# A change to a kernel

A Trainium2 kernel in Tile. Each change is traced through the code before it is run; then its result is given, and at the end why.

## The inputs

From the reference program:

~~~python
D_MODEL = 2048
BATCH = 1
SEQ = 256
DEPTH = 1
FOX_HEAD_DIM = 128
FOX_WIDTH = D_MODEL // 2
FOX_HEADS = FOX_WIDTH // FOX_HEAD_DIM
RWKV_HEAD_DIM = 64
RWKV_WIDTH = D_MODEL // 2
RWKV_HEADS = RWKV_WIDTH // RWKV_HEAD_DIM
DECAY_LORA = max(32, int(round(D_MODEL ** 0.5 * 1.8 / 32)) * 32)
AAA_LORA = max(32, int(round(D_MODEL ** 0.5 * 1.8 / 32)) * 32)
Q_BLOCK = 128
RMS_EPS = 1e-6
GN_EPS = 64e-5
L2_EPS = 1e-12
FOX_SIZES = (FOX_WIDTH, FOX_WIDTH, FOX_WIDTH, FOX_WIDTH, FOX_HEADS)
RWKV_SIZES = (RWKV_WIDTH, RWKV_WIDTH, RWKV_WIDTH, RWKV_WIDTH, DECAY_LORA, AAA_LORA)
FOX_COLS = sum(FOX_SIZES)
RWKV_COLS = sum(RWKV_SIZES)
IN_COLS = FOX_COLS + RWKV_COLS + 2 * D_MODEL
CHUNK = 64
EPS = 1e-6
CONV_WIDTH = 1024
CONV_K = 3
MLA_HEADS = 16
Q_LORA = 512
KV_LORA = 512
QK_NOPE = 128
QK_ROPE = 64
V_HEAD = 128
MLA_WIDTH = MLA_HEADS * V_HEAD
ROPE_THETA = 10000.0
MEM_TOKENS = 256
MEM_HEADS = 4
MEM_HEAD_DIM = 256
MEM_WIDTH = MEM_HEADS * MEM_HEAD_DIM
def setup_inputs(seed=0):
    out = dict(first_inputs(seed))
    for name, value in second_inputs(seed + 1).items():
        if name != "x":
            out[name + "_2"] = value
    return out
def setup_inputs(seed=0):
    import zlib
    import numpy as np
    out = dict(_drawn_inputs(seed))
    spreads = {}
    factors = {'rwkv_w2': 8.0,
     'rwkv_a0': 5.337,
     'rwkv_k_k': 4.762,
     'rwkv_k_a': 3.73,
     'rwkv_r_k': 4.365,
     'rwkv_ln_w': 4.186,
     'rwkv_ln_b': 8.0,
     'norm_g_2': 4.478,
     'mla_q_norm_g_2': 40.998,
     'mla_kv_norm_g_2': 50.559,
     'mla_qn_nope_g_2': 40.382,
     'mla_qn_rope_g_2': 58.968,
     'mla_kn_nope_g_2': 48.071,
     'mla_kn_rope_g_2': 61.665,
     'mem_norm_g_2': 36.639,
     'mem_qn_g_2': 42.091,
     'mem_kn_g_2': 46.526}
    for name, (base, spread) in spreads.items():
        noise = np.random.default_rng([zlib.crc32(name.encode()), seed]).standard_normal(out[name].shape)
        drawn = base * np.exp(spread * noise) if base else spread * noise
        out[name] = __import__('jax').numpy.asarray(drawn.astype(out[name].dtype))
    for name, factor in factors.items():
        out[name] = (out[name] * factor).astype(out[name].dtype)
    return out
~~~

## The kernel

This version passes the check below. Parts that the changes do not touch are left out, as marked.

~~~python
import math
from contextlib import ExitStack
import numpy as np
import concourse.bass as bass
import concourse.tile as tile
from concourse import mybir
from concourse._compat import with_exitstack
F32 = mybir.dt.float32
F32R = mybir.dt.float32r
I32 = mybir.dt.int32
AF = mybir.ActivationFunctionType
ALU = mybir.AluOpType
AX = mybir.AxisListType
PSUM = bass.MemoryType.PSUM
DRAM = bass.MemoryType.DRAM
NEG = -1.0e30
def _tiles(start, n):
    return [[(start + 128 * i, 128)] for i in range(n)]
def weight_groups():
    g = []
    def add(name, src, k, tiles, tm=False):
        g.append({"name": name, "src": src, "kt": k // 128, "tiles": tiles, "tm": tm})
# ... lines 23 to 50 left out
    def conv(b):
        for i, nm in enumerate(("cg", "cu", "cz", "cb")):
            add(f"{nm}{b}", w, 2048, _tiles((0, 2048, 3072, 1024)[i] + 512 * b, 4), tm=True)
    def heads(h):
        if h % 2 == 0:
            add(f"qr{h // 2}", "w_uq_2", 512,
                [[(192 * (8 * (h // 2) + 2 * i + e) + 128, 64) for e in range(2)] for i in range(4)], tm=True)
        add(f"qn{h}", "w_uq_2", 512, [[(192 * (4 * h + i), 128)] for i in range(4)], tm=True)
        add(f"kn{h}", "w_ukv_2", 512, [[(256 * (4 * h + i), 128)] for i in range(4)], tm=True)
        add(f"kv{h}", "w_ukv_2", 512, [[(256 * (4 * h + i) + 128, 128)] for i in range(4)], tm=True)
    def gated(gate, start, proj, src, k, j):
        add(f"{gate}{j}", w, 2048, _tiles(start + 512 * j, 4), tm=True)
        add(f"{proj}{j}", src, k, _tiles(512 * j, 4), tm=True)
# ... lines 64 to 109 left out
PARAMS = [
# ... lines 111 to 115 left out
PCOL = {}
# ... lines 117 to 120 left out
NPAR = _o
def pack_params(inp):
    def flat(n):
        return np.asarray(inp[n]).reshape(-1)
    mix = flat("rwkv_shift_mix")
    zeros = np.zeros(128, np.float32)
    def padded(v):
        return np.concatenate([v, zeros[:128 - len(v)]])
    fb = np.zeros(128, np.float32)
    fb[96:104] = flat("fox_forget_bias")
    v = {
# ... lines 132 to 137 left out
        "qr_g": np.tile(flat("mla_qn_rope_g_2"), 2), "kn_g": flat("mla_kn_nope_g_2"),
        "kr_g": np.tile(flat("mla_kn_rope_g_2"), 2), "mem_g": flat("mem_norm_g_2"),
# ... lines 140 to 145 left out
CONSTS = [("ident", 128), ("invf", 1), ("sgn", 1), ("rmask", 128), ("cmask", 256)]
CCOL = {}
# ... lines 148 to 151 left out
NCON = _o
NCON2 = CCOL["rmask"][0]
def make_consts():
# ... lines 155 to 162 left out
    v = {
        "ident": np.eye(128), "rmask": rmask * 1.0, "cmask": np.concatenate([np.zeros((128, 128)), causal], 1),
        "invf": np.tile(inv, 4)[:, None], "sgn": np.where(s < 32, -1.0, 1.0)[:, None]
# ... lines 166 to 170 left out
SELS = [("e64", 224), ("e128", 224), ("blk", 128), ("cen", 128), ("row", 8)]
SCOL = {}
# ... lines 173 to 176 left out
NSEL = _o
def make_selectors():
    p = np.arange(128)
    x = np.arange(224) - 96
    e64 = x[None, :] // 16 == p[:, None] // 64
    e128 = np.tile(x // 32 == 0, (128, 1))
    blk = (p[:, None] // 64) == (p[None, :] // 64)
    row = (p[:, None] % 32 == np.arange(8)[None, :]) & (p[:, None] < 64)
    return np.concatenate([e64, e128, blk, np.eye(128) - blk / 64.0, row], 1).astype(np.float32)
@with_exitstack
def hybrid_kernel(ctx: ExitStack, tc: tile.TileContext, io, out):
    nc = tc.nc
    TE, ACT, DVE, POOL = nc.tensor, nc.scalar, nc.vector, nc.gpsimd
    clock = {"pe": 0.0, "dve": 0.0, "act": 0.0}
    def fsz(ap):
        n = 1
        for s in ap.shape[1:]:
            n *= s
        return n
    def tt(o, a, b, op):
        clock["dve"] += CD + fsz(o) / 960.0
        DVE.tensor_tensor(out=o, in0=a, in1=b, op=op)
    def mul(o, a, b):
        tt(o, a, b, ALU.mult)
    def add(o, a, b):
        tt(o, a, b, ALU.add)
    def sub(o, a, b):
        tt(o, a, b, ALU.subtract)
    def ts(o, a, s1, op0, s2=None, op1=None):
        clock["dve"] += CD + fsz(o) / 1920.0
        if op1 is None:
            DVE.tensor_scalar(out=o, in0=a, scalar1=s1, scalar2=None, op0=op0)
        else:
            DVE.tensor_scalar(out=o, in0=a, scalar1=s1, scalar2=s2, op0=op0, op1=op1)
    def stt(o, a, s, b, op0, op1):
        clock["dve"] += CD + fsz(o) / 960.0
        DVE.scalar_tensor_tensor(out=o, in0=a, scalar=s, in1=b, op0=op0, op1=op1)
    def vcopy(o, a):
        clock["dve"] += CD + fsz(o) / 1920.0
        DVE.tensor_copy(o, a)
    def red(o, a, op):
        clock["dve"] += CD + fsz(a) / 960.0
        DVE.tensor_reduce(out=o, in_=a, axis=AX.X, op=op)
    def act(o, a, f, scale=1.0, bias=None, accum=None):
        clock["act"] += CA + fsz(o) / 1200.0
        kw = {}
        if bias is not None:
            kw["bias"] = bias
        if accum is not None:
            kw["accum_out"] = accum
        ACT.activation(out=o, in_=a, func=f, scale=scale, **kw)
    def acopy(o, a, scale=1.0):
        act(o, a, AF.Copy, scale=scale)
    def mm(o, l, r, start=True, stop=True):
        n = fsz(o)
        clock["pe"] += max(PEF + n / 2400.0, 0.109) if l.dtype == F32R else max(n / 600.0, fsz(l) / 1200.0)
        TE.matmul(o, lhsT=l, rhs=r, start=start, stop=stop)
    cpool = ctx.enter_context(tc.tile_pool(name="const", bufs=1))
    wpool = ctx.enter_context(tc.tile_pool(name="wts", bufs=4))
    apool = ctx.enter_context(tc.tile_pool(name="acts", bufs=NA4))
    spool = ctx.enter_context(tc.tile_pool(name="small", bufs=NB1))
    gpool = ctx.enter_context(tc.tile_pool(name="gps", bufs=5, space=PSUM))
    ppool = ctx.enter_context(tc.tile_pool(name="sps", bufs=3, space=PSUM))
    dpool = ctx.enter_context(tc.tile_pool(name="scr", bufs=1, space=DRAM))
    serial = [0]
    def nm(s):
        serial[0] += 1
        return f"{s}_{serial[0]}"
    def a4(name, dt=F32):
        return apool.tile([128, 4, 256], dt, name=nm(name), tag="a4")
    def b1(name, dt=F32, shape=(128, 256)):
        return spool.tile(list(shape), dt, name=nm(name), tag="b1")
    def b2(name, dt=F32):
        return spool.tile([128, 512], dt, name=nm(name), tag="b2", bufs=NB2)
    def ev(name, n=256):
        return spool.tile([128, 512], F32, name=nm(name), tag="ev", bufs=2)[:, :n]
    def tiny(name, n):
        return spool.tile([128, n], F32, name=nm(name), tag="tiny", bufs=8)
    def bank(name):
        return ppool.tile([128, 512], F32, name=nm(name), tag="s")
    par = cpool.tile([128, NPAR], F32, name="par")
    con = cpool.tile([128, NCON2], F32, name="con")
    con1 = cpool.tile([128, NCON - NCON2], F32, name="con1", tag="early_late2")
    xt = [a4("xt") for _ in range(4)]
    nc.scalar.dma_start(out=par, in_=io["params"])
    def pc(n, i=0, k=1, p0=0, p1=128):
        o = PCOL[n][0]
        return par[p0:p1, o + i:o + i + k]
    def cc(n, p0=0, p1=128, c0=0, c1=None):
        o, w = CCOL[n]
        t, o = (con, o) if o < NCON2 else (con1, o - NCON2)
        return t[p0:p1, o + c0:o + (w if c1 is None else c1)]
    def sel(n, c0, c1, p1=128):
        return conr[0:p1, SCOL[n] + c0:SCOL[n] + c1]
    conr = cpool.tile([128, NSEL], F32R, name="conr")
    ones_r = conr[:, SCOL["e128"] + 96:SCOL["e128"] + 97].to_broadcast([128, 128])
    one1 = cpool.tile([128, 1], F32, name="one1")
# ... lines 274 to 278 left out
    omm = cpool.tile([128, 34], F32, name="omm")
    hw0 = cpool.tile([128, 8], F32, name="hw0")
    ha0 = cpool.tile([128, 8], F32, name="ha0")
    ka2 = cpool.tile([128, 8], F32, name="ka2")
    oka = cpool.tile([128, 8], F32, name="oka")
    qns = cpool.tile([128, 2], F32, name="qns")
    mqs = cpool.tile([128, 2], F32, name="mqs")
    def derive_params():
        mu0 = PCOL["mu_r"][0]
        ts(omm, par[:, mu0:mu0 + 34], -1.0, ALU.mult, 1.0, ALU.add)
        ts(hw0, pc("w0", 0, 8), 0.5, ALU.mult)
        ts(ha0, pc("a0", 0, 8), 0.5, ALU.mult)
        ts(ka2, pc("k_a", 0, 8), 0.5, ALU.mult)
        ts(oka, pc("k_a", 0, 8), -0.5, ALU.mult, 1.0, ALU.add)
        ts(qns, par[:, PCOL["qn_g"][0]:PCOL["qn_g"][0] + 2], 192.0 ** -0.5, ALU.mult)
        ts(mqs, pc("mqn_g", 0, 2), 256.0 ** -0.5, ALU.mult)
    MU = {"r": ("mu_r", 0), "kr": ("mu_kr", 8), "vr": ("mu_vr", 16), "zb": ("mu_zb", 24), "wd": ("mu_wd", 32), "ad": ("mu_ad", 33)}
# ... lines 296 to 299 left out
    def block_at(i):
        if i >= 12:
            return i
        return 4 + 2 * (i // 3) + i % 3 - 1 if i % 3 else i // 3
    def half(p):
        return slice(512 * p, 512 * p + 512)
    def dma_to(n):
        while st["dma"] < min(n, nblk):
            i = st["dma"]
            j = block_at(i)
            raw_t[j] = wpool.tile([128, 1024], F32, name=nm("raw"), tag="raw", bufs=NRAW)
# ... lines 311 to 323 left out
    def conv_to(n):
        while st["conv"] < min(n, nblk):
# ... lines 326 to 328 left out
            hi_t[j] = wpool.tile([128, 1024], F32R, name=nm("whi"), tag="hi", bufs=NHI)
            lo_t[j] = wpool.tile([128, 1024], F32R, name=nm("wlo"), tag="lo", bufs=NHI)
# ... lines 331 to 334 left out
            st["conv"] += 1
            dma_to(i + 1 + NRAW)
    pace = {'m': MARGIN[0], 's': SLACK[0]}
    jobs = []
    class Job:
        def __init__(self, gen):
            self.gen, self.done, self.soft, self.ready = gen, False, False, 0.0
        def step(self):
            before = dict(clock)
            try:
                self.soft = next(self.gen) == SOFT
            except StopIteration:
                self.done = True
            for e in ("dve", "act"):
                if clock[e] > before[e]:
                    self.ready = max(self.ready, clock[e] + HOP)
        def waits(self):
            return self.done or (not self.soft and clock["pe"] < self.ready)
    forced = [False]
    def lag(n=LAG):
        t = clock["pe"] + n
        while clock["pe"] < t and not forced[0]:
            yield
    def spawn(gen, first=False):
        j = Job(gen)
        jobs.insert(0 if first else len(jobs), j)
        return j
    def finish(*js):
        forced[0] = True
        while any(not j.done for j in js):
            for j in js:
                if not j.done:
                    j.step()
        forced[0] = False
        jobs[:] = [j for j in jobs if not j.done]
    def busy():
        return max(clock["dve"], clock["act"]) > clock["pe"] + pace['m']
    def pump():
        for e in ("dve", "act"):
            clock[e] = max(clock[e], clock["pe"] - pace['s'])
        for j in list(jobs[:MAXJOBS]):
            for _ in range(NSTEP):
                if busy() or j.waits():
                    break
                j.step()
                if not j.soft:
                    break
        jobs[:] = [j for j in jobs if not j.done]
    def gemm(name, pairs, evac):
        e = byname[name]
        cols, per, kt, base, nt = e["cols"], e["per"], e["kt"], e["off"], len(e["tiles"])
# ... lines 386 to 388 left out
        for b0 in range(0, e["nb"], step):
            bl = list(range(base + b0, base + min(b0 + step, e["nb"])))
            conv_to(bl[-1] + 1)
            conv_to(bl[-1] + 1 + AHEAD)
            ks = [(b, i, (b - base) * per + i) for b in bl for i in range(per)]
            if acc is None:
                acc = [gpool.tile([128, 512], F32, name=nm(f"acc.{name}"), tag="g") for _ in range(2 if e["tm"] else nt)]
# ... lines 396 to 429 left out
    def tm4(t):
        return t.rearrange("p a b -> p (a b)").rearrange("p (t c) -> p t c", t=2)
# ... lines 432 to 463 left out
    def to_channels(x, dst, gain):
        for i in range(2):
            ps = bank("tc").rearrange("p (c t) -> p c t", c=2)
            for c in range(2):
                for t in range(2):
                    o = 256 * i + 128 * c
                    TE.transpose(ps[:, c, 128 * t:128 * t + 128], in_=x[:, t, o:o + 128], identity=cc("ident"))
                    clock["pe"] += 0.11
            yield
            for c in range(2):
                acopy(dst[:, 2 * i + c, :], ps[:, c, :], scale=gain(2 * i + c))
            yield
    def evac_rows(d, b, name):
        t4 = tm4(out4(name))
        d[b] = t4
        return lambda t, ps: acopy(t4[:, t, :], ps)
    def make_pair(q, x, pair):
        making[q, id(pair[0])] = spawn(to_pair(x, pair), True)
    def split(src, hi, lo):
        acopy(hi, src)
        sub(lo, src, hi.bitcast(F32))
    def mm2(o, l, hi, lo, start=True, stop=True):
        mm(o, l, hi, start=start, stop=False)
        mm(o, l, lo, start=False, stop=stop)
    def new_pair(name):
        return a4(name + "h", F32R), a4(name + "l", F32R)
    def claim(t):
        DVE.memset(t[:, 0, 0:1].bitcast(F32) if t.dtype != F32 else t[:, 0, 0:1], 0.0)
        return t
    def out4(name, dt=F32):
        return claim(a4(name, dt))
    def out_pair(name):
        return tuple(claim(t) for t in new_pair(name))
# ... lines 497 to 513 left out
    def run(gen):
        for _ in gen:
            pass
    def rs512(x, n=512):
        y, t, g = b2("rsy"), b2("rst"), b2("rsg")
        yield from rsqrt(x, y[:, :n], t[:, :n], g[:, :n])
        rs512.out = y[:, :n]
    def head_rs(sq, which, scale, eps, op=ALU.add):
# ... lines 522 to 533 left out
        d = dpool.tile([8, 256], F32, name=nm("hd"), tag="hd", bufs=4)
# ... lines 535 to 547 left out
    la2f = la2.rearrange("p a b -> p (a b)")
    dma_to(NRAW)
    def fold(sq, r, i):
        add(sq[:, 0:2, :], sq[:, 0:2, :], sq[:, 2:4, :])
        if i:
            add(r, r, sq[:, 0, :])
            add(r, r, sq[:, 1, :])
        else:
            add(r, sq[:, 0, :], sq[:, 1, :])
    def sumsq_start(tiles):
        ps = bank("ssq")
        r = b1("sqr")
        for i, x in enumerate(tiles):
            sq = a4("sq")
            act(sq, x, AF.Square)
            fold(sq, r, i)
            yield
        mm(ps[:, :256], ones, r)
        sumsq_start.out = ps[:, :256]
    def mean_rsqrt(ps, n, eps):
        ms = b1("ms")
        ts(ms, ps, 1.0 / n, ALU.mult, eps, ALU.add)
        y = b1("rsn")
        t, g = b1("t"), b1("g")
        yield from rsqrt(ms, y, t, g)
        mean_rsqrt.out = y
    def norm_pairs(tiles, gain, rs, name, pairs):
        for i, x in enumerate(tiles):
            f = a4("nf")
            for c in range(4):
                stt(f[:, c, :], x[:, c, :], gain(4 * i + c), rs, ALU.mult, ALU.mult)
            p = new_pair(name)
            split(f, p[0], p[1])
            pairs.append(p)
            yield
    xg = []
    r0 = b1("sqr")
    def start_tile(i):
        x = xt[i]
        p = new_pair("xg")
        xg.append(p)
        for cs in ((range(2), range(2, 4)) if i == 0 else (range(4),)):
            for c in cs:
                acopy(p[0][:, c, :], x[:, c, :], scale=pc("norm_gain", 4 * i + c))
            for c in cs:
                stt(p[1][:, c, :], x[:, c, :], pc("norm_gain", 4 * i + c), p[0].bitcast(F32)[:, c, :], ALU.mult,
                    ALU.subtract)
            if cs[0] == 0:
                conv_to(3 * i + 1)
    def start_squares(i):
        sq = a4("sq")
        act(sq, xt[i], AF.Square)
        fold(sq, r0, i)
    def halves():
        d = {}
        def f(c):
            if c // 2 not in d:
                d[c // 2] = ev("late", 512)
            return d[c // 2][:, 256 * (c % 2):256 * (c % 2) + 256]
        return f
    def shifted(dst, ps, key, c, p1=128, late=None):
        name, o = MU[key]
        acopy(dst, ps, scale=omm[0:p1, o + c:o + c + 1])
        if late is None:
            stt(dst[:, 1:256], ps[:, 0:255], pc(name, c, 1, 0, p1), dst[:, 1:256], ALU.mult, ALU.add)
        else:
            acopy(late[:, 0:255], ps[:, 0:255], scale=pc(name, c, 1, 0, p1))
            add(dst[:, 1:256], dst[:, 1:256], late[:, 0:255])
# ... lines 616 to 618 left out
    def evac_shift(key, b):
        t = out4(key)
        rkv[key, b] = t
        late = halves()
        def f(c, ps):
            shifted(t[:, c, :], ps, key, 4 * b + c, late=late(c))
        return f
    def evac_scaled(key, b):
        t, xs = out4(key), out4("xs")
        rkv[key, b] = t
        def f(c, ps):
            acopy(xs[:, c, :], ps)
            mul(xs[:, c, :], xs[:, c, :], rs)
            shifted(t[:, c, :], xs[:, c, :], key, 4 * b + c)
        return f
    acc_l = [bank("lora")[:, :256] for _ in range(2)]
    acc_r = [gpool.tile([128, 512], F32, name=nm("acc.r0"), tag="g")[:, :256] for _ in range(4)]
# ... lines 636 to 669 left out
    def start_job():
        yield from norm_pairs(xt, lambda c: pc("norm_gain", c), rs, "h", h)
        xt.clear()
    j0 = spawn(start_job())
    TH = [a4("TH") for _ in range(2)]
    TA = [a4("TA") for _ in range(2)]
    cneg = cpool.tile([128, 256], F32R, name="cneg", tag="early_late")
    ctm = cpool.tile([128, 16], F32, name="ctm")
# ... lines 678 to 729 left out
    YB = [None, None]
    def rwkv_job(b):
# ... lines 732 to 736 left out
        LW = a4("LW")
# ... lines 738 to 742 left out
        LC = a4("LC")
# ... lines 744 to 755 left out
        KK, SQ = a4("KK"), a4("SQ")
# ... lines 757 to 764 left out
        AR = [a4("AR").rearrange("p a b -> p (a b)").rearrange("p (u k s) -> p u k s", u=8, k=2) for _ in range(2)]
        BK = [a4("BK").rearrange("p a b -> p (a b)").rearrange("p (u k s) -> p u k s", u=8, k=2) for _ in range(2)]
# ... lines 767 to 773 left out
        AV = a4("AV")
# ... lines 775 to 799 left out
        BV = a4("BV")
# ... lines 801 to 810 left out
        BT = [a4("BT").rearrange("p a b -> p (a b)").rearrange("p (u k) -> p u k", u=8) for _ in range(2)]
        SV = [a4("SV").rearrange("p a b -> p (a b)").rearrange("p (u k s) -> p u k s", u=8, k=2) for _ in range(2)]
# ... lines 813 to 834 left out
        GG = []
        Ld = dpool.tile([2, 2, 16, 32, 32], F32, name=nm("Ld"), tag="Ld", bufs=2)
# ... lines 837 to 858 left out
        LB = flat(W1)[0:64, :].rearrange("p (s t) -> p s t", s=32)
        XB = flat(W2)[0:64, :].rearrange("p (t c) -> p t c", t=32)
        XT = flat(W2)[64:128, :].rearrange("p (c t) -> p c t", c=32)
# ... lines 862 to 864 left out
        YF = a4("YF").rearrange("p a b -> p (a b)").rearrange("p (u t) -> p u t", u=16)
        POOL.memset(YF, 0.0)
        yield from lag()
        for j in range(31):
            n, w = 31 - j, j + 1
            o = 512 * (j % 2)
            TM = flat(W3)[0:64, o:o + n * w].rearrange("p (i c) -> p i c", i=n)
# ... lines 872 to 876 left out
        Xd = dpool.tile([2, 2, 16, 32, 32], F32, name=nm("Xd"), tag="Xd", bufs=2)
        Yd = dpool.tile([2, 2, 16, 32, 32], F32, name=nm("Yd"), tag="Yd", bufs=2)
        POOL.dma_start(out=Xd.rearrange("a b u s t -> (a b u) (s t)"), in_=flat(W2)[0:64, :])
        POOL.dma_start(out=Yd.rearrange("a b u s t -> (a b u) (s t)"), in_=flat(W2)[64:128, :])
        XA = b2("XA").rearrange("p (u c) -> p u c", u=16)
# ... lines 882 to 898 left out
        UA = b2("UA").rearrange("p (u c) -> p u c", u=16)
# ... lines 900 to 917 left out
        ZL = a4("ZL").rearrange("p a b -> p (a b)").rearrange("p (u v) -> p u v", u=16)
# ... lines 919 to 928 left out
        S = None
        for c in range(4):
            u_of = lambda j: 4 * j + c
            Z = ZL[:, c:16:4, :]
# ... lines 933 to 972 left out
            if c < 3:
                S = b1("S").rearrange("p (j v) -> p j v", j=4)
# ... lines 975 to 984 left out
        CE, SQ = a4("CE"), a4("SQ")
# ... lines 986 to 1008 left out
    def evac_q(b):
        t = out4("fq")
        fq[b] = t
        return lambda c, ps: acopy(t[:, c, :], ps, scale=128.0 ** -0.5)
    def evac_copy(d, b, name):
        t = out4(name)
        d[b] = t
        return lambda c, ps: acopy(t[:, c, :], ps)
    def evac_tm(d, b, name):
        def f(t, ps):
            if t not in d:
                d[t] = a4(name).rearrange("p a b -> p (a b)")
            acopy(d[t][:, 512 * b:512 * b + 512], ps)
        return f
    def silu2(dst, ps):
        t = ev("th")
        act(t, ps, AF.Tanh, scale=0.5)
        stt(dst, t, 1.0, ps, ALU.add, ALU.mult)
    def evac_silu(d, b, name):
        t = out4(name)
        d[b] = t
        return lambda c, ps: silu2(t[:, c, :], ps)
# ... lines 1031 to 1044 left out
    def fox_job(b):
# ... lines 1046 to 1048 left out
        for i in range(4):
# ... lines 1050 to 1071 left out
            PT = b2("PT")
# ... lines 1073 to 1090 left out
    def rwkv_second():
        finish_inline = jr0
        while not finish_inline.done:
            yield
        yield from rwkv_job(1)
    jr1 = spawn(rwkv_second())
    jf, fzd = [], set()
    def evac_v(b):
        t4 = out4("fv").rearrange("p a b -> p (a b)")
        fv[b] = t4
        return lambda t, ps: acopy(t4[:, 512 * t:512 * t + 512], ps)
# ... lines 1102 to 1109 left out
    def evac_zb(b):
        t = out4("szb")
        szb[b] = t
        late = halves()
        def f(c, ps):
            d = b1("zb")
            shifted(d, ps, "zb", 4 * b + c, late=late(c))
            silu2(t[:, c, :], d)
        return f
    for b in range(2):
        gemm(f"zb{b}", h, evac_zb(b))
    def gate(d):
        g = tm4(out4("gate"))
        d["g"] = g
        return lambda t, ps: act(g[:, t, :], ps, AF.Tanh, scale=0.5)
    gt = {}
    MF = []
# ... lines 1127 to 1158 left out
        def evac_pr(t, ps, mf=MF[j], g=gb[j]):
            x = ev("pr", 512)
            stt(x, g[:, t, :], 1.0, ps, ALU.add, ALU.mult)
            add(mf[:, t, :], mf[:, t, :], x)
# ... lines 1163 to 1169 left out
    def mem_job():
        mt = []
        for i in range(4):
            t = a4("mt")
            POOL.dma_start(out=t, in_=io["memT"][:, 4 * i:4 * i + 4, :])
            mt.append(t)
        yield
        yield
        yield from sumsq_start(mt)
        yield from mean_rsqrt(sumsq_start.out, 2048.0, 1e-6)
        yield from norm_pairs(mt, lambda c: pc("mem_g", c), mean_rsqrt.out, "memn", memn)
# ... lines 1181 to 1186 left out
    def x1_sums(j, x):
        g = tm4(a4("x1g"))
        XG.append(g)
        for t in range(2):
            mul(g[:, t, :], x[:, t, :], fg[j // 2][:, j % 2, :])
            act(b2("sq1"), x[:, t, :], AF.Square, accum=sums[:, 0, t, j:j + 1])
            yield
            act(b2("sq2"), g[:, t, :], AF.Square, accum=sums[:, 1, t, j:j + 1])
        yield
# ... lines 1196 to 1200 left out
        def evac_x1(t, ps, x=x):
            stt(x[:, t, :], ps, 0.5, x[:, t, :], ALU.mult, ALU.add)
# ... lines 1203 to 1206 left out
    xbd = [dpool.tile([128, 2, 512], F32, name=nm("xbd")) for _ in range(4)]
# ... lines 1208 to 1236 left out
    def mem_norm(d, gain):
        for b in range(2):
            yield from tm_norm(d[b], 256, 1e-6)
            t = a4("mc")
            yield from to_channels(d[b], t, lambda c: gain(c % 2))
            d[b] = t
# ... lines 1243 to 1248 left out
    rope = cpool.tile([128, 2, 2, 2, 64], F32, name="rope")
# ... lines 1250 to 1283 left out
    def turn(x, i, n):
        v = x.rearrange("p t (n c) -> p t n c", c=64)
        b = a4("turn").rearrange("p a b -> p (a b)")[:, :128 * n].rearrange("p (t n c) -> p t n c", t=2, c=64)
        tab = lambda j: rope[:, i, j, :, :].unsqueeze(2).to_broadcast([128, 2, n, 64])
        mul(b, v, tab(1))
        mul(v, v, tab(0))
        yield
        sub(v[:, :, :, 0:32], v[:, :, :, 0:32], b[:, :, :, 32:64])
        add(v[:, :, :, 32:64], v[:, :, :, 32:64], b[:, :, :, 0:32])
        yield
# ... lines 1294 to 1296 left out
    def latent_job(d, gain, name):
        x = d[0]
        yield from tm_norm(x, 512, 1e-6)
        p = new_pair(name)
        lat[name] = [p]
        yield from to_pair(x, p, lambda c: pc(gain, c))
    KRh = cpool.tile([128, 256], F32R, name="KRh", tag="early_late")
    KRl2 = cpool.tile([128, 2, 256], F32R, name="KRl", tag="early_late2")
# ... lines 1305 to 1363 left out
        def evac_cz(t, ps):
            act(z[:, t, :], ps, AF.Tanh, scale=0.5)
            stt(z[:, t, :], z[:, t, :], 1.0, ps, ALU.add, ALU.mult)
        gemm(f"cz{b}", h2, evac_cz)
        p = out_pair("oc")
        oc.append(p)
        def evac_cb(t, ps):
            finish(jc)
            mul(g[:, t, :], g[:, t, :], ps)
            stt(g[:, t, :], z[:, t, :], 0.5, g[:, t, :], ALU.mult, ALU.mult)
        gemm(f"cb{b}", h2, evac_cb)
        make_pair(b, g, p)
    lo = {}
    qr, qn, kn, kv = {}, {}, {}, {}
    def mla_job(g):
        qt, kt_, o = a4("qc"), a4("kc"), a4("mo")
        lo[g] = o
        for x, t, gain in ((qn[g], qt, qns[:, 0:1]), (kn[g], kt_, pc("kn_g"))):
            yield from tm_norm(x, 128, 1e-6)
            yield from to_channels(x, t, lambda c: gain)
        for i in range(4):
            hd = 4 * g + i
            q, k = qt[:, i, :], kt_[:, i, :]
            qro = qr[hd // 8][hd % 2][:, (hd % 8) // 2, :]
            ps = bank("ls")
            outs = [ps[:, 0:128], ps[:, 128:384]]
            for t, w in enumerate(outs):
                mm(w, q[:, 128 * t:128 * t + 128], k[:, 0:128 + 128 * t], start=t == 0, stop=False)
            for t, w in enumerate(outs):
                for x in (KRh, KRl[hd % 2]):
                    mm(w, qro[:, 128 * t:128 * t + 128], x[:, 0:128 + 128 * t], start=False, stop=t == 1 and x is not KRh)
            yield
            DVE.memset(ps[0:64, 64:128], NEG)
            DVE.memset(ps[0:64, 320:384], NEG)
            clock["dve"] += 0.5
            sm = b2("sm")
            parts = [sm[:, 0:128], sm[:, 128:384]]
            yield from softmax_rows([ps[:, 0:128], ps[:, 128:384]], parts, None)
            pt = bank("lpt")
            for j in range(3):
                TE.transpose(pt[:, 128 * j:128 * j + 128], in_=sm[:, 128 * j:128 * j + 128], identity=cc("ident"))
                clock["pe"] += 0.11
            yield
            PT = b2("PT")
            acopy(PT[:, 0:384], pt[:, 0:384])
            yield
            po = bank("lpo")
            v0, v1 = kv[g][:, 128 * i:128 * i + 128], kv[g][:, 512 + 128 * i:640 + 128 * i]
            mm(po[:, 0:128], v0, PT[:, 0:128])
            mm(po[:, 128:256], v0, PT[:, 128:256], start=True, stop=False)
            mm(po[:, 128:256], v1, PT[:, 256:384], start=False, stop=True)
            yield
            acopy(o[:, i, :], po[:, 0:256])
        del qn[g], kn[g], kv[g]
    jq = {}
    def q_rope_all(g):
        x = qr.pop(g)
        yield from tm_norm(x, 64, 1e-6)
        yield from turn(x, 0, 8)
        both = [a4("qro", F32R) for _ in range(2)]
        for i in range(2):
            ps = bank("tc").rearrange("p (c t) -> p c t", c=2)
            for c in range(2):
                for t in range(2):
                    o = 256 * i + 128 * c
                    TE.transpose(ps[:, c, 128 * t:128 * t + 128], in_=x[:, t, o:o + 128], identity=cc("ident"))
                    clock["pe"] += 0.11
            yield
            cs = slice(2 * i, 2 * i + 2)
            for e in range(2):
                p, o = slice(64 * e, 64 * e + 64), slice(64 - 64 * e, 128 - 64 * e)
                acopy(both[e][p, cs, :], ps[p, :, :])
                sub(both[e][o, cs, :], ps[p, :, :], both[e][p, cs, :].bitcast(F32))
            yield
        qr[g] = both
    def mla_seq(g, after):
        while any(not j.done for j in after):
            yield
        yield from mla_job(g)
    prev = []
    def head_groups(g):
        if g % 2 == 0:
            gemm(f"qr{g // 2}", lat["cq"], evac_rows(qr, g // 2, "qr"))
            jq[g // 2] = spawn(q_rope_all(g // 2))
        gemm(f"qn{g}", lat["cq"], evac_rows(qn, g, "qn"))
        gemm(f"kn{g}", lat["ckv"], evac_rows(kn, g, "kn"))
        t4 = out4("kv").rearrange("p a b -> p (a b)")
        kv[g] = t4
        gemm(f"kv{g}", lat["ckv"], lambda t, ps: acopy(t4[:, 512 * t:512 * t + 512], ps))
        prev.append(spawn(mla_seq(g, [jq[g // 2]] + prev[-1:])))
    mq, szm, om = {}, {}, []
    def mem_attn():
        yield from mem_norm(mq, lambda c: mqs[:, c:c + 1])
        for b in range(2):
            p = new_pair("om")
            for e in range(2):
                hd = 2 * b + e
                ps = bank("ms")
                for t in range(2):
                    for c in range(2):
                        mm(ps[:, 256 * t:256 * t + 256], mq[b][:, 2 * e + c, 128 * t:128 * t + 128], mk[b][:, 2 * e + c, :],
                           start=c == 0, stop=c == 1)
                    yield
                sm = b2("msm")
                parts = [sm[:, 0:256], sm[:, 256:512]]
                yield from softmax_rows([ps[:, 0:256], ps[:, 256:512]], parts, None)
                pt = bank("mpt")
                for mt in range(2):
                    for t in range(2):
                        o = 256 * mt + 128 * t
                        TE.transpose(pt[:, o:o + 128], in_=sm[:, 256 * t + 128 * mt:256 * t + 128 * mt + 128],
                                     identity=cc("ident"))
                        clock["pe"] += 0.11
                yield
                PT = b2("mPT")
                acopy(PT, pt)
                yield
                po = bank("mpo")
                for c in range(2):
                    for mt in range(2):
                        mm(po[:, 256 * c:256 * c + 256], mv[mt][:, 256 * hd + 128 * c:256 * hd + 128 * c + 128],
                           PT[:, 256 * mt:256 * mt + 256], start=mt == 0, stop=mt == 1)
                    yield
                of = b2("mof").rearrange("p (a b) -> p a b", a=2)
                cs = slice(2 * e, 2 * e + 2)
                stt(of, po.rearrange("p (a b) -> p a b", a=2), 0.5, szm[b][:, cs, :], ALU.mult, ALU.mult)
                split(of, p[0][:, cs, :], p[1][:, cs, :])
                yield
            om.append(p)
    MG = []
    def evac_gated(j):
        if j == len(MG):
            m0 = tm4(out4("mg"))
            MG.append(m0)
            return lambda t, ps: stt(m0[:, t, :], gt["g"][:, t, :], 1.0, ps, ALU.add, ALU.mult)
        mg = MG[j]
        def f(t, ps):
            x = ev("ga", 512)
            stt(x, gt["g"][:, t, :], 1.0, ps, ALU.add, ALU.mult)
            add(mg[:, t, :], mg[:, t, :], x)
        return f
    for b in range(2):
        gemm(f"mq{b}", h2, evac_rows(mq, b, "mq"))
    for b in range(2):
        gemm(f"mz{b}", h2, evac_silu(szm, b, "szm"))
    finish(*jl2)
    finish(*jk)
    ja = spawn(mem_attn())
    head_groups(0)
    conv_groups(0)
    head_groups(1)
    conv_groups(1)
    finish(ja)
    mq.clear(), mk.clear(), mv.clear(), szm.clear()
    for j in range(4):
        gemm(f"gm{j}", h2, gate(gt))
        gemm(f"mo{j}", om, evac_gated(j))
        if j == 0:
            head_groups(2)
    om.clear()
    for j in range(4):
        gemm(f"gc{j}", h2, gate(gt))
        gemm(f"co{j}", oc, evac_gated(j))
        if j == 0:
            head_groups(3)
            lat.clear()
    oc.clear()
    finish(*prev)
    ol = []
    for j in range(4):
        p = out_pair("ol")
        ol.append(p)
        def evac_lz(c, ps, p=p, j=j):
            t = b1("lz")
            silu2(t, ps)
            stt(t, t, 0.5, lo[j][:, c, :], ALU.mult, ALU.mult)
            split(t, p[0][:, c, :], p[1][:, c, :])
        gemm(f"lz{j}", h2, evac_lz)
    lo.clear()
    mg = []
    for j in range(4):
        gemm(f"gl{j}", h2, gate(gt))
        p = out_pair("mg")
        mg.append(p)
        gemm(f"lo{j}", ol, evac_gated(j))
        make_pair(j, MG[j], p)
    MG.clear()
    ol.clear()
    h2.clear()
    def evac_out(j):
        x = tm4(a4("xo"))
        nc.gpsimd.dma_start(out=x, in_=xbd[j])
        def f(t, ps):
            stt(x[:, t, :], ps, 0.5, x[:, t, :], ALU.mult, ALU.add)
            nc.sync.dma_start(out=out[128 * t:128 * t + 128, 512 * j:512 * j + 512], in_=x[:, t, :])
        return f
    for j in range(4):
        gemm(f"w2{j}", mg, evac_out(j))
NWARM = 5
MAGIC = 12582912.0
TWO_PI = (6.28125, 0.0019350051879882812, 3.0199159819567e-07)
NA4, NB1, NB2 = 32, 7, 5
NRAW, NHI, AHEAD = 4, 4, 3
MARGIN, SLACK = (1.5, 0), (1.5, 1)
MAXJOBS, NSTEP = 3, 6
CD, CA, PEF = 0.15, 0.17, 0.0133
LAG, HOP = 5, 1.5
SOFT = 1
def kernel(**inputs):
    import concourse.bacc as bacc
    from concourse.bass_utils import run_bass_kernel_spmd
    a = {k: np.asarray(v) for k, v in inputs.items()}
    def channel_major(v):
        return np.ascontiguousarray(v.reshape(256, 16, 128).transpose(2, 1, 0))
    arrays = {
        "xT": channel_major(a["x"]),
        "xtm": np.ascontiguousarray(a["x"].reshape(2, 128, 4, 512).transpose(1, 2, 0, 3)),
        "fng": np.ascontiguousarray(np.broadcast_to(a["final_norm_gain"].reshape(1, 2048), (128, 2048))),
        "cwt": np.ascontiguousarray(np.broadcast_to(
            a["conv_w_2"].reshape(3, 2, 512).transpose(1, 0, 2)[None], (128, 2, 3, 512))),
        "memT": channel_major(a["mem_2"]),
        "pos": np.ascontiguousarray(a["positions_2"].reshape(2, 128).T),
        "ropeg": np.ascontiguousarray(np.broadcast_to(np.stack(
            [a["mla_qn_rope_g_2"].reshape(64), a["mla_kn_rope_g_2"].reshape(64),
             np.tile(np.power(10000.0, -np.arange(32) / 32).astype(np.float32), 2)])[None], (128, 3, 64))),
        "params": pack_params(a),
        "consts": make_consts(),
        "selectors": make_selectors(),
        "w2": np.ascontiguousarray(a["rwkv_w2"].reshape(96, 1024)),
        "a2": np.ascontiguousarray(a["rwkv_a2"].reshape(96, 1024)),
        "W": pack_weights(a),
    }
    nc = bacc.Bacc("TRN2", target_bir_lowering=False, num_devices=1)
    io = {n: nc.dram_tensor(f"in_{n}", v.shape, mybir.dt.from_np(v.dtype), kind="ExternalInput").ap()
          for n, v in arrays.items()}
    out = nc.dram_tensor("out_tm", (256, 2048), F32, kind="ExternalOutput").ap()
    with tile.TileContext(nc, schedule_with_timeline_sim=True) as tc:
        hybrid_kernel(tc, io, out)
    r = run_bass_kernel_spmd(nc, [{f"in_{n}": v for n, v in arrays.items()}], core_ids=[0])
    return np.asarray(r.results[0]["out_tm"]).reshape(1, 256, 2048)
~~~

## The check

Each version is built for the chip and then run in the instruction-level simulator with its race detector on. The run must end, and the outputs must be finite and agree with the reference within bounds. A version can fail by a data race, a semaphore race, a deadlock, NaN or inf, wrong values, a read of memory that it has not written, or a refusal by the build. The simulator fills memory that was never written with NaN and refuses most reads of bytes that still belong to an earlier tile. Tile gives a tile its slot at its first write; tiles of one tag take their slots in the order in which the code first writes them, while other ready work may be reordered; a deadlock over slots is found when the kernel is built. The race detector takes semaphore waits and drains, with what follows from them, as order. Queue order serves between TensorE's matmuls and transposes, except in the row-tile case below; on another engine it does not order a compute instruction's write after an earlier compute instruction's read, whatever the distance. It also counts as data races, when nothing orders them, two engines on one PSUM bank and 32-partition quadrant, reads included; two matmuls from different row tiles of one tiling mode into one bank and quadrant; and two Pool instructions in which different Q7 cores both read or both write the same 16 partitions, the cores being counted from each operand's start partition. A wait on an engine's compute instruction covers its earlier compute instructions. Most reads of SBUF or PSUM bytes last written under another tensor's name are refused, padding included.

## Change 1, to the kernel above

~~~diff
--- before.py
+++ after.py
@@ -1562,8 +1562,8 @@
 NWARM = 5
 MAGIC = 12582912.0
 TWO_PI = (6.28125, 0.0019350051879882812, 3.0199159819567e-07)
-NA4, NB1, NB2 = 32, 7, 5
-NRAW, NHI, AHEAD = 4, 4, 3
+NA4, NB1, NB2 = 31, 7, 5
+NRAW, NHI, AHEAD = 4, 5, 4
 MARGIN, SLACK = (1.5, 0), (1.5, 1)
 MAXJOBS, NSTEP = 3, 6
 CD, CA, PEF = 0.15, 0.17, 0.0133
~~~

### Trace

1. The diff has one hunk of two lines. `NA4` goes from 32 to 31: tag "a4" in `apool`, SBUF, one slot fewer. `NRAW` stays 4. `NHI` goes from 4 to 5: tags "hi" and "lo" in `wpool`, one slot more each. `AHEAD` goes from 3 to 4: the second `conv_to` call in `gemm` runs one block further ahead. No PSUM tag, semaphore, shape or index expression changes.

2. Slot sizes per partition. `a4` is `apool.tile([128, 4, 256], dt, ..., tag="a4")`: 4 x 256 x 4 = 4096 bytes. `hi_t[j]` and `lo_t[j]` are `wpool.tile([128, 1024], F32R, ..., bufs=NHI)`: 4096 bytes each. The change is therefore -4096 + 2 x 4096 = +4096 bytes per partition. One slot is given back where two are taken.

3. Does +4096 fit? The limit first. The Trainium skill's SBUF page gives 224 KiB active on trn2, less 16 KiB of DMA-descriptor scratch, so about 208 KiB, or 212992 bytes. The pools are all entered through `ctx.enter_context` and stay open together, so their tags add up.

4. The large tags after the change are as follows. "raw" is 4 x 4096 = 16384. "hi" is 5 x 4096 = 20480. "lo" is 20480, giving 57344. "a4" is 31 x 4096 = 126976, giving 184320. "b1" is 7 x 256 x 4 = 7168, giving 191488. "b2" is 5 x 2048 = 10240, giving 201728. "ev" is 2 x 2048 = 4096, giving 205824. That leaves about 7,000 bytes for "tiny" and the whole of `cpool`.

5. `cpool` from printed shapes. `conr` has NSEL = 224 + 224 + 128 + 128 + 8 = 712 columns, 2848 bytes. `con` stops at `NCON2 = CCOL["rmask"][0]`, which is 128 + 1 + 1 = 130 columns, 520 bytes. Tag "early_late2" takes the larger of `con1` (384 columns, 1536) and `KRl2` (2 x 256 x 4 = 2048), so 2048. Tag "early_late" holds `cneg` and `KRh`, 1024. `rope` is 2 x 2 x 2 x 64 x 4 = 2048. These come to 8488, already above that.

6. Small ones: `omm` 136, `hw0`, `ha0`, `ka2`, `oka` 128 together, `qns` and `mqs` 16, `ctm` 64, `one1` 4, in all 348. `par` holds at least `mu` 34, norm gain 16, `mem_g` 16 and w0, a0, k_a at 8 each: 90 columns, 360 bytes. The printed lower bound is 205824 + 8488 + 348 + 360 = 215020 bytes. Lines 274 to 278, other const tiles, and "tiny" can only add to that.

7. Is this sum consistent with the passing version? There it is 215020 - 4096 = 210924, about 1,900 bytes below the limit, which leaves room for the unseen tiles and eight "tiny" slots. With the change it is 2028 bytes above 212992 before any unseen tile. Could tag sharing reduce it? The two shared tags are already counted once each; `rope` has its own name and no tag. The DRAM pool and PSUM pools occupy no SBUF. Nothing printed gives the 2028 bytes back.

8. Would `AHEAD` = 4 against five slots break the conversion ring? The bodies of `conv_to` and `gemm` are partly left out. For one block, `conv_to(bl[-1] + 1 + AHEAD)` asks for the current block plus four more, which is five tiles in each of "hi" and "lo", matching `NHI` = 5; formerly four against four. `dma_to(i + 1 + NRAW)` is unchanged. The ring stays proportionate for single-block steps; the unseen `step` is not guessed at.

9. Would 31 "a4" slots deadlock? Releases depend on left-out jobs such as `h2_job` and `conv_job`, so the peak of live tiles cannot be counted from printed lines. It is a possible fault, found at build as well, but it is not established here.

10. Weighing: the SBUF overflow holds on every schedule, because tag sizes and counts do not depend on order, and it is met during allocation, before any run. The lack of an "a4" slot is only possible. The one reservation is that the 208 KiB figure is stated as approximate, with the overflow about 2 KiB from printed tiles alone. The forecast is that the build will refuse the kernel for lack of SBUF space.

Verdict before the run: the build refuses it (chance of passing: 7 in 100).

### Result

The version was refused by the build.

~~~text
ValueError: Not enough space for pool "small" with 21.5 kb per partition, max_allocated=0 in MemoryType.SB. There was 18.40625 kb per partition left
  Pool allocated at kernel.py:237
  line 1601, in kernel: hybrid_kernel(tc, io, out)
~~~

## Trying a fix

Steps 2 to 7 found this fault: pool "small" needs 21.5 kb with 18.40625 kb left, so 3168 bytes are missing. The repair must free them; one "raw" slot gives 4096, keeping `NHI`, `AHEAD` and `NA4` as changed, whereas a 30th-slot limit on "a4" risks deadlock.

~~~diff
--- before.py
+++ after.py
@@ -1564,5 +1564,5 @@
 TWO_PI = (6.28125, 0.0019350051879882812, 3.0199159819567e-07)
 NA4, NB1, NB2 = 31, 7, 5
-NRAW, NHI, AHEAD = 4, 5, 4
+NRAW, NHI, AHEAD = 3, 5, 4
 MARGIN, SLACK = (1.5, 0), (1.5, 1)
 MAXJOBS, NSTEP = 3, 6
~~~

The raw ring falls to 12288 bytes, so pool "small" finds 22.40625 kb for its 21.5 kb, with 928 bytes over. `dma_to(NRAW)` and `dma_to(i + 1 + NRAW)` follow the count, so each block is still loaded before its conversion. Two risks remain: left-out lines of `dma_to` may tie other loads to the first four blocks, and 31 "a4" slots may deadlock, which the space refusal would have hidden. The second weighs more. Chance of passing: 66 in 100.

The patched version passed the check.

The pass confirms that one "raw" slot frees enough SBUF and that 31 `a4` slots do not deadlock here; the patched version was not run on a chip. It cures the fault for the check and keeps all three changed counts, giving up one block of load-ahead. That each block is still loaded before its conversion rested on left-out lines of `dma_to` and `conv_to`. Setting `NA4` to 30 would free as many bytes; the deadlock feared there, "a 30th-slot limit", rests on left-out jobs and was not tested.

## Why change 1 failed

A pool needs its full size per partition in what the pools placed before it have left; the rule comes from the message. `small` is entered after `const`, `wts` and `acts`, so it met a shortage that `wts` had brought about. Before the change `small` fitted with 928 bytes to spare, less than the net growth of one 4096-byte slot.

On a chip. The build refuses this version, so no program exists and nothing reaches a chip.

The trace in hindsight. The forecast was right. Steps 4 to 7 decided it: their lower bound was already 2028 bytes over 212992. The message puts the shortage 1140 bytes above that; 512 of it fits eight "tiny" slots of 16 columns, a width that is not printed, and 628 falls to unprinted tiles, further columns of `par` or padding if 212992 is the true limit, a figure that the message does not print. Step 8 rested on partly left-out `conv_to` and `gemm`, step 9 on left-out jobs. The patched version also has 31 `a4` slots and `AHEAD` at 4, and it passed, so neither was a fault there.

To carry over. When a change trades slots between pool tags, multiply each change of count by the bytes per partition of the tag's largest tile and net them, then compare the growth with the space left for all pools open together; here one slot given up did not pay for two of the same size.
